# Two-layer encoder: gated WKV recurrence, then cached stick-breaking attention

A Trainium2 kernel in Tile, and a series of changes to it. Each change is traced through the code, then its result is given.

The kernel runs layer A, a chunked WKV recurrence over 16 head pairs, and then layer B, attention over 16 heads with a key and value cache. Most work is written as small closures that `at(t, fn, *args)` files in an agenda at `t`, plus any offset that the table `SHIFT`, left out here, holds for it; the traces give `t` alone. `flush` sorts the agenda by time, and that sorted order is the order in which the code issues the instructions of the closures. TensorE computes projections and chunk products into PSUM pools such as `mmp` and `aux`, ScalarE copies and applies table functions, VectorE does most of the elementwise work, and SP moves tiles to DRAM scratch such as `rca_d`, `mz_d` and `y_d` and back. High-precision products split each operand into a high and a low F32R part. Tile derives the semaphores from the reads and writes of each tile, and a tag's `bufs` limits how many of its tiles are live at once.

## The inputs

The reference program's inputs, by name, type and shape:

~~~text
x_prompt: float32 [1, 512, 1024]
x_sample: float32 [1, 32, 1024]
cache_k: float32 [1, 128, 16, 128]
cache_v: float32 [1, 128, 16, 128]
state_wkv: float32 [1, 1, 32, 64, 64]
state_shift: float32 [1, 1, 1024]
c_prompt: float32 [1, 1024]
c_sample: float32 [1, 1024]
a_norm_g: float32 [1, 1024]
a_ada_w: float32 [1, 1024, 3072]
a_ada_b: float32 [1, 3072]
a_w_in: float32 [1, 1024, 8192]
a_mu_in: float32 [1, 4, 1024]
a_mu_w: float32 [1, 1024]
a_mu_a: float32 [1, 1024]
a_w0: float32 [1, 2048]
a_w1: float32 [1, 1024, 64]
a_w2: float32 [1, 64, 2048]
a_a0: float32 [1, 2048]
a_a1: float32 [1, 1024, 64]
a_a2: float32 [1, 64, 2048]
a_k_k: float32 [1, 2048]
a_k_a: float32 [1, 2048]
a_r_k: float32 [1, 32, 64]
a_ln_g: float32 [1, 2048]
a_ln_b: float32 [1, 2048]
a_w_out: float32 [1, 2048, 1024]
kv_norm_g: float32 [1024]
kv_w: float32 [1024, 4096]
k_gain: float32 [128]
b_norm_g: float32 [1, 1024]
b_ada_w: float32 [1, 1024, 3072]
b_ada_b: float32 [1, 3072]
b_w_in: float32 [1, 1024, 4096]
b_q_gain: float32 [1, 128]
b_w_out: float32 [1, 2048, 1024]
~~~

## The kernel

This version passes the check below. Parts that the changes do not touch are left out, as marked.

~~~python
from contextlib import ExitStack
import numpy as np
import concourse.bass as bass
import concourse.tile as tile
from concourse import mybir
from concourse.masks import make_identity
from concourse._compat import with_exitstack
F32 = mybir.dt.float32
F32R = mybir.dt.float32r
BF16 = mybir.dt.bfloat16
AF = mybir.ActivationFunctionType
ALU = mybir.AluOpType
PSUM = bass.MemoryType.PSUM
DRAM = bass.MemoryType.DRAM
P = 128
D = 1024
E = 2048
NK = D // P
NE = E // P
SEQ = 512
DEC = 32
T = SEQ + DEC
HT = T // 2
C = 64
NCH = 9
TP = NCH * C
KAPPA = float(np.exp(-0.5))
RMS_EPS = 1e-6
GN_EPS = 64e-5
L2_EPS = 1e-12
BIG = -1.0e30
SHIFT = {
# ... lines 33 to 77 left out
def bc(ap, shape):
    return ap.broadcast_to(shape)
@with_exitstack
def tile_encoder(ctx: ExitStack, tc: tile.TileContext, i, o):
    nc = tc.nc
    V, A, G, TE, SY = nc.vector, nc.scalar, nc.gpsimd, nc.tensor, nc.sync
    const = ctx.enter_context(tc.tile_pool(name="const", bufs=1))
    wp = ctx.enter_context(tc.tile_pool(name="wp", bufs=2))
    dram = ctx.enter_context(tc.tile_pool(name="dram", bufs=1, space=DRAM))
    mmp = ctx.enter_context(tc.tile_pool(name="mmp", bufs=2, space=PSUM))
    aux = ctx.enter_context(tc.tile_pool(name="aux", bufs=3, space=PSUM))
    def auxt():
        return aux.tile([P, 512], F32, tag="aux", name="aux")
    manual_on = [True]
    def table():
        act = A.preload_act_table_set("natural_log_exp_and_others")
        if not manual_on[0]:
            tc.keep_in_program_order(act)
    ident = const.tile([P, P], F32, name="ident")
    make_identity(nc, ident)
    identb = const.tile([P, P], BF16, name="identb")
    V.tensor_copy(identb, ident)
    ones = const.tile([P, P], F32, name="ones")
    G.memset(ones, 1.0)
    blk = const.tile([P, P], F32, name="blk")
# ... lines 103 to 105 left out
    cen = const.tile([P, P], F32, name="cen")
    V.scalar_tensor_tensor(cen, blk, -1.0 / 64, ident, ALU.mult, ALU.add)
    epsl2 = const.tile([P, 1], F32, name="epsl2")
    G.memset(epsl2, L2_EPS)
    epsrms = const.tile([P, 1], F32, name="epsrms")
    G.memset(epsrms, RMS_EPS)
    epsgn = const.tile([P, 1], F32, name="epsgn")
    G.memset(epsgn, GN_EPS)
    cmask = const.tile([P, 2, C], F32, name="cmask")
# ... lines 115 to 123 left out
    xp = ctx.enter_context(tc.tile_pool(name="xp", bufs=4, reuse_waits="tile"))
    p1a_cm = tc.tile_pool(name="p1a", bufs=1, reuse_waits="tile")
    p1a = p1a_cm.__enter__()
    tc.swap_default_side()
    p1b_cm = tc.tile_pool(name="p1b", bufs=1, reuse_waits="tile")
    p1b = p1b_cm.__enter__()
    tc.swap_default_side()
    chp_cm = tc.tile_pool(name="chp", bufs=2, space=PSUM)
    chp = chp_cm.__enter__()
    yp_cm = tc.tile_pool(name="yp", bufs=1, space=PSUM)
    yp = yp_cm.__enter__()
    def xtile(dt=F32R):
        return xp.tile([P, NK, T], dt, tag="x", name="x")
    vecs = {}
    vrows = {}
    def rows_load(names, tag):
        t = p1b.tile([P, P], F32, tag="vrow" + tag[-1], name="vrow" + tag)
# ... lines 141 to 145 left out
    def rows_turn(tag):
# ... lines 147 to 149 left out
        out = const.tile([P, rows], F32, name="vec" + tag)
# ... lines 151 to 155 left out
    def v8(ap):
        return ap.rearrange("o (k p) -> (o k) p", p=P)
    def ada_mm(ps, k, wt, gn):
        for j in range(gn):
            TE.matmul(ps[32 * j:32 * j + 2, :], cT[:, k, :], wt[:, j * 512:(j + 1) * 512],
                      start=k == 0, stop=k == NK - 1, tile_position=(0, 32 * j))
# ... lines 162 to 170 left out
    def modulation(ada_t, g, tag):
        s1 = const.tile([P, NK, 2], F32, name="s1" + tag)
# ... lines 173 to 177 left out
    AHEAD = 3
    WMORE = 2
    WBUF = 3
    RBUF = 4
    KH = NK // 2
# ... lines 183 to 185 left out
    def wfetch(n, kh):
        raw = wp.tile([P, KH, P], F32, tag="wraw", name="wraw", bufs=RBUF)
        SY.dma_start(raw, wsrc[n][kh * KH * P:(kh + 1) * KH * P].rearrange("(k p) c -> p k c", p=P))
        return raw
    def wsplit(raw):
# ... lines 191 to 194 left out
        hi, lo = (pool.tile([P, KH, P], F32R, tag=f"{nm}{n}", name=nm, bufs=1) for nm in ("whi", "wlo"))
# ... lines 196 to 198 left out
    def wload(n):
        wready[n] = [wsplit(wfetch(n, kh)) for kh in range(2)]
# ... lines 201 to 206 left out
    def proj(xparts, consume, cnt):
# ... lines 208 to 211 left out
        for half in range(2):
            ps = mmp.tile([P, 512], F32, tag="mm", name="mm")
# ... lines 214 to 224 left out
    def cols(w, base, n):
        return w[:, base + n * P:base + (n + 1) * P]
# ... lines 227 to 241 left out
    for n in range(NK):
        wsrc += [cols(b_out[0:D], 0, n), cols(b_out[D:E], 0, n)]
    def split(src, hi, lo):
        A.copy(hi, src)
        V.tensor_tensor(out=lo, in0=src, in1=hi.bitcast(F32), op=ALU.subtract)
    xT_d = dram.tile([P, NK, T], F32, name="xT_d")
    mz_d = dram.tile([P, NK, T], F32, name="mz_d")
    rca_d = dram.tile([NE, P, 3, T], F32, name="rca_d")
    y_d = dram.tile([NE, P, T], F32, name="y_d")
    sz_d = dram.tile([NE, P, T], F32, name="sz_d")
    xm_d = dram.tile([NK, P, T], F32, name="xm_d")
# ... lines 253 to 255 left out
    xall = p1b.tile([P, NK * T], F32, tag="dx", name="xall")
    xtok = [(xall[:, n * D:(n + 1) * D], P) for n in range(4)]
    xtok.append((p1b.tile([DEC, D], F32, tag="lrm", name="xts"), DEC))
# ... lines 259 to 267 left out
    def aw_load(k):
        if k % 2 == 0:
            aw.append(xtile(F32).rearrange("p k t -> p (k t)"))
        SY.dma_start(aw[-1][:, k % 2 * E:(k % 2 + 1) * E], i["a_ada_w"][0][k * P:(k + 1) * P, 0:E])
# ... lines 272 to 276 left out
    lr = p1b.tile([P, NK, P], F32, tag="lr", name="lr")
# ... lines 278 to 280 left out
    pada = yp.tile([P, 512], F32, tag="y", name="pada")
    V.memset(pada, 0.0)
    rows_turn("c")
    cT = const.tile([P, NK, 2], F32, name="cT")
    V.tensor_copy(cT[:, :, 0], vecs["c_p"])
    V.tensor_copy(cT[:, :, 1], vecs["c_s"])
    ss = const.tile([P, 5], F32, name="ss")
    G.memset(ss, 1.0)
    for n, (t, rows) in enumerate(xtok):
        junk = p1a.tile([P, D], F32, tag="sgat", name="junk", bufs=2)
# ... lines 291 to 293 left out
    pss = chp.tile([P, 512], F32, tag="ch", name="pss")
# ... lines 295 to 304 left out
    lrm = p1b.tile([P, NK, P], F32, tag="lrm", name="lrm")
    diag = p1a.tile([P, 5, P], F32, tag="sgat", name="diag", bufs=2)
    rstd = p1a.tile([P, T], F32, tag="rout", name="rstdx", bufs=2)
# ... lines 308 to 316 left out
    h = p1b.tile([P, NK, T], F32, name="h")
# ... lines 318 to 322 left out
    adaA = const.tile([P, 24, 2], F32, name="adaA")
    adaB = const.tile([P, 24, 2], F32, name="adaB")
    for k in range(NK):
        ada_mm(pada, k, aw[k // 2][:, k % 2 * E:(k % 2 + 1) * E], 4)
    ada_turn(pada, adaA, vecs["ada_ab"], p1a.tile([P, 512], F32, tag="sgat", name="adar", bufs=2), 0, 4)
# ... lines 328 to 340 left out
    dx = p1b.tile([P, NK, T], F32, tag="dx", name="dx")
# ... lines 342 to 347 left out
    def mixed(j, k, hi, lo):
        t = p1b.tile([P, T], F32, tag="mixt", name="mixt", bufs=3)
        V.scalar_tensor_tensor(t, dx[:, k, :], vecs["mu"][:, j * NK + k:j * NK + k + 1], h[:, k, :], ALU.mult, ALU.add)
        A.copy(hi[:, k, :], t)
        V.tensor_tensor(out=lo[:, k, :], in0=t, in1=hi[:, k, :].bitcast(F32), op=ALU.subtract)
    def hmod(k):
        A.activation(h[:, k, 0:SEQ], h[:, k, 0:SEQ], AF.Identity, scale=s1A[:, k, 0:1], bias=adaA[:, k, 0:1])
        A.activation(dx[:, k, 0:1], h[:, k, 0:1], AF.Copy, scale=-1.0)
    xr = [p1a.tile([P, NK, T], F32R, name="xr" + n) for n in "hl"]
    low = p1a.tile([P, T], F32, name="low")
    pl, pr = [auxt(), auxt()], [mmp.tile([P, 512], F32, tag="mm", name="mm") for _ in range(2)]
    def quantum_r0(k):
        wh, wl = wready[0][k // KH]
        for half in range(2):
            for n, (a, b) in enumerate(((wh, xr[0]), (wh, xr[1]), (wl, xr[0]))):
                TE.matmul(pr[half][:, :HT], a[:, k % KH, :], b[:, k, halves[half]], start=k + n == 0,
                          stop=k == NK - 1 and n == 2)
    hmod(0)
    for k in range(NK):
        if k + 1 < NK:
            hmod(k + 1)
        V.tensor_tensor(out=dx[:, k, 1:SEQ], in0=h[:, k, 0:SEQ - 1], in1=h[:, k, 1:SEQ], op=ALU.subtract)
        mixed(0, k, *xr)
        for half in range(2):
            for n, (w, x) in enumerate([(lr, h), (lrm, dx)]):
                TE.matmul(pl[half][:, :HT], w[:, k, :], x[:, k, halves[half]], start=n + k == 0,
                          stop=n == 1 and k == NK - 1)
        quantum_r0(k)
    m01 = p1a.tile([P, TP], F32, name="m01")
    G.memset(m01, 1.0)
    G.memset(m01.rearrange("p (c t) -> p c t", t=C)[:, :, 0:1], 0.0)
    pada = yp.tile([P, 512], F32, tag="y", name="pada")
# ... lines 380 to 385 left out
    ada_turn(pada, adaA, vecs["ada_ab"], p1a.tile([P, 512], F32, tag="sgat", name="adar", bufs=2), 16, 2)
    rows_turn("b")
    rows_turn("dc")
    ka1 = const.tile([P, NE], F32, name="ka1")
    V.tensor_scalar(out=ka1, in0=vecs["k_a"], scalar1=-1.0, scalar2=1.0, op0=ALU.mult, op1=ALU.add)
    qg = const.tile([P, 1], F32, name="qg")
    V.tensor_scalar(out=qg, in0=vecs["q_gain"], scalar1=float(P ** -0.5), scalar2=None, op0=ALU.mult)
    qinit = const.tile([108, 11, 32], F32, name="qinit")
    def identity_rows():
        idd = dram.tile([33, 32], F32, name="idd")
# ... lines 396 to 400 left out
    def last_rows():
        hl = p1b.tile([P, 2, NK], F32, name="hl")
# ... lines 403 to 406 left out
        hlT = p1b.tile([16, P], F32, name="hlT")
# ... lines 408 to 411 left out
    def open_a():
        p1b_cm.__exit__(None, None, None)
        tc.swap_default_side()
        pools["A_cm"] = tc.tile_pool(name="wkA", bufs=1, reuse_waits="tile")
        pools["A"] = pools["A_cm"].__enter__()
        tc.swap_default_side()
    def open_b():
# ... lines 419 to 422 left out
        pools["B_cm"] = tc.tile_pool(name="wkB", bufs=1, reuse_waits="tile")
        pools["B"] = pools["B_cm"].__enter__()
    class wk:
        @staticmethod
        def tile(shape, dt, tag, name, bufs=1, of=None):
# ... lines 428 to 431 left out
            return pools["B" if late else "A"].tile(shape, dt, tag=tag, name=name, bufs=bufs)
    def f9(ap):
        return ap.rearrange("p (c t) -> p c t", t=C)
    nd_d = dram.tile([NE, 36, 32, 32], F32, name="nd_d")
    qd_d = dram.tile([NE, 36, 33, 32], F32, name="qd_d")
# ... lines 437 to 440 left out
    def at(t, fn, *args):
        names = fn.__qualname__.split(".<locals>.")[1:]
        name = names[-1]
        alike = name in ("row", "add", "quantum", "x", "u", "s") or (name == "y" and args != (8,))
        key = " ".join([layer[0]] + names + [str(a) for a in args if not alike])
        agenda.append((t + SHIFT.get(key, 0.0), len(agenda), fn, args))
    def flush():
        agenda.sort(key=lambda e: e[:2])
# ... lines 449 to 453 left out
        def load(kh):
            parts[kh] = wfetch(idx, kh)
        def split_w(kh):
            parts[kh] = wsplit(parts[kh])
# ... lines 458 to 460 left out
    def plan_proj(x, idx, t0, t1, evac):
        ps = [None, None]
        def quantum(half, k):
            if k == 0:
                ps[half] = mmp.tile([P, 512], F32, tag="mm", name="mm")
            wh, wl = wready[idx][k // KH]
            xh, xl = x
            s = slice(half * HT, (half + 1) * HT)
            for n, (a, b) in enumerate(((wh, xh), (wh, xl), (wl, xh))):
                TE.matmul(ps[half][:, :HT], a[:, k % KH, :], b[:, k, s], start=k + n == 0,
                          stop=k == NK - 1 and n == 2)
        def done(half):
            evac(half, ps[half][:, :HT], slice(half * HT, (half + 1) * HT))
        dt = (t1 - t0) / (2 * NK)
        for half in range(2):
            for k in range(NK):
                at(t0 + dt * (half * NK + k), quantum, half, k)
            at(t0 + dt * (half + 1) * NK + 0.015, done, half)
    def plan_a(q):
# ... lines 480 to 482 left out
        def load():
            q.rca = wk.tile([P, 3, TP], F32, tag="rca", name="rca")
# ... lines 485 to 488 left out
        def alloc():
            q.ks = wk.tile([P, TP], F32, tag="ks", name="ks")
            G.memset(q.ks[:, T:TP], 0.0)
        at(t0 - 0.5, alloc)
        plan_proj(xk, q.kw, *q.kslot, lambda half, ps, s: A.copy(q.ks[:, s], ps))
        def decays():
            q.gx = wk.tile([P, NCH, C + 1], F32, tag="gx", name="gx")
# ... lines 496 to 498 left out
        def decays2():
            A.activation(q.sg, q.sg, AF.Exp, scale=KAPPA)
            q.gc = wk.tile([P, NCH], F32, tag="gc", name="gc", bufs=4)
# ... lines 502 to 504 left out
        def rscaled():
            V.tensor_tensor(out=q.ar[:, :, 1, :], in0=f9(q.r), in1=q.gx[:, :, 1:C + 1], op=ALU.mult)
        at(t0 + 0.17, rscaled)
        def rate():
            q.k2 = wk.tile([P, TP], F32, tag="k2", name="k2")
            A.activation(q.k2, q.a, AF.Identity, scale=col("k_a"), bias=ka1[:, p:p + 1])
        at(t0 - 0.18, rate)
        def square(half):
            s = halves[half]
            if half == 0:
                q.sq = wk.tile([P, TP], F32, tag="sq", name="sq")
# ... lines 516 to 520 left out
        def norm(half):
            ps[half] = auxt()
            TE.matmul(ps[half][:, :HT], blk, q.sq[:, halves[half]], start=True, stop=True)
# ... lines 524 to 527 left out
        def kkn(half):
            s = halves[half]
            V.scalar_tensor_tensor(q.sq[:, s], q.ks[:, s], col("k_k"), q.sq[:, s], ALU.mult, ALU.mult)
# ... lines 531 to 534 left out
        def ktimes():
            V.tensor_tensor(q.k2, q.ks, q.k2, ALU.mult)
        at(t0 + 0.05, ktimes)
        def keys():
            q.kb = wk.tile([P, NCH, 3, C], F32, tag="kb", name="kb")
            V.tensor_tensor(out=q.kb[:, :, 1, :], in0=f9(q.k2), in1=f9(q.sg), op=ALU.mult)
        at(t0 + 0.075, keys)
        def kka():
            q.kka = q.ks
            V.tensor_tensor(out=q.kka, in0=q.sq, in1=q.a, op=ALU.mult)
        at(t0 + 0.125, kka)
        def kscaled():
            q.ar = wk.tile([P, NCH, 2, C], F32, tag="ar", name="ar", bufs=3, of=q.p)
            V.tensor_tensor(q.ar[:, :, 0, :], f9(q.sq), q.gx[:, :, 0:C], ALU.mult)
        at(t0 + 0.14, kscaled)
        def mb(hd):
            hs = slice(64 * hd, 64 * hd + 64)
            V.scalar_tensor_tensor(q.kb[hs, :, 2 - 2 * hd, :], f9(q.kka)[hs], -1.0, f9(q.sg)[hs], ALU.mult, ALU.mult)
        at(t0 + 0.19, mb, 0)
        at(t0 + 0.215, mb, 1)
        def bonus():
            q.rk = wk.tile([P, T], F32, tag="rk", name="rk", bufs=2, of=q.p)
            V.tensor_tensor(out=q.rk, in0=q.r[:, 0:T], in1=q.k2[:, 0:T], op=ALU.mult)
        at(t0 + 0.32, bonus)
    def plan_lm(q):
        t0 = q.p
        def kw(c, hd):
            return q.kb[64 * hd:64 * hd + 64, c, 1 - hd:3 - hd].rearrange("p a t -> p (a t)")
        pp = {}
        def prod(c):
            if c == 0:
                q.lm = wk.tile([P, 2, NCH, 2, C], F32, tag="lm", name="lm", bufs=3, of=q.p)
# ... lines 567 to 576 left out
        for c in range(NCH):
            at(t0 + 0.29 + 0.03 * c + 0.02 * (c // 4), prod, c)
        for g, (c0, n) in enumerate(((0, 4), (4, 4), (8, 1))):
            tg = t0 + 0.29 + 0.03 * (c0 + n - 1) + 0.02 * g + 0.013
            at(tg, mask, c0, n, 0)
            at(tg + 0.02, mask, c0, n, 1)
        def turn(c):
            if c == 0:
                q.kbt = wk.tile([P, NCH, P], F32, tag="kbt", name="kbt", bufs=3, of=q.p)
# ... lines 586 to 590 left out
        def tcopy(c0, n, hd):
            A.copy(q.kbt[:, c0:c0 + n, 64 * hd:64 * hd + 64],
                   pp["t", hd][:, :n * C].rearrange("p (c f) -> p c f", f=C))
# ... lines 594 to 598 left out
    def plan_b(q):
        t0 = q.p
        nd, qd = nd_d[q.p], qd_d[q.p]
        def nblock(hd, b):
            r0 = 64 * (1 - hd) + 32 * b
            return q.lm[r0:r0 + 32, hd, :, 0, 32 * b:32 * b + 32]
        def store(hd, b):
            m = (2 * hd + b) * NCH
            SY.dma_start(nd[m:m + NCH].rearrange("c s t -> s c t"), nblock(hd, b))
        def fetch(hd, b):
            m = (2 * hd + b) * NCH
            SY.dma_start(nblock(hd, b), qd[m:m + NCH, 0:32].rearrange("c s t -> s c t"))
# ... lines 611 to 614 left out
        def load(g):
            if g == 0:
                q.npt = wk.tile([108, 32, 32], F32, tag="npt", name="npt")
            SY.dma_start(q.npt[36 * g:36 * g + 36], nd)
        def out(g):
            SY.dma_start(qd.rearrange("m (i g) t -> g m i t", g=3)[g], q.qp[36 * g:36 * g + 36])
# ... lines 621 to 623 left out
        def init():
            q.qp = wk.tile([108, 11, 32], F32, tag="qp", name="qp")
            G.tensor_copy(q.qp, qinit)
        at(t0 + 0.78, init)
        def row(j):
            ni, nt = j // 3 + 1, 31 - j
            tmp = wk.tile([108, 11, 32], F32, tag="qtmp", name="qtmp")
# ... lines 631 to 633 left out
        def add(j):
            ni = j // 3 + 1
            G.tensor_tensor(q.qp[:, 0:ni, j + 1:32], q.qp[:, 0:ni, j + 1:32], q.tt, ALU.add)
# ... lines 637 to 640 left out
    def plan_m(q):
# ... lines 642 to 645 left out
        def turn(hd):
            if hd == 0:
                q.mt = wk.tile([P, NCH, 32], F32, tag="mt", name="mt")
# ... lines 649 to 655 left out
        def lcopy(hd):
            A.copy(q.mt[r2(hd)].rearrange("p c t -> p (c t)"), ps[0][r2(hd), :32 * NCH])
# ... lines 658 to 663 left out
        def rcopy(hd):
            A.copy(q.lm[r1(hd), hd, :, 0, 32:64], ps[1][r1(hd), :32 * NCH].rearrange("p (m t) -> p m t", t=32))
# ... lines 666 to 671 left out
    def plan_v(q):
        p, t0 = q.p, q.p + 1
        def evac(half, ps, s):
            if half == 0:
                q.vs = wk.tile([P, C + TP], F32, tag="vs", name="vs", bufs=3, of=q.p)
                G.memset(q.vs[:, 0:C], 0.0)
                G.memset(q.vs[:, C + T:], 0.0)
                q.bv = q.vs[:, C:C + T]
            A.copy(q.bv[:, s], ps)
        plan_proj(xv, q.vw, t0, t0 + 0.5, evac)
        pw = {}
        def turn(w0):
            n = min(4, NCH + 1 - w0)
            if w0 == 0:
                q.vu = wk.tile([P, NCH, 2, C], F32, tag="vu", name="vu", bufs=2)
# ... lines 687 to 690 left out
        def tcopy(w0):
            n = min(4, NCH + 1 - w0)
            pv = pw[w0].rearrange("p (w h f) -> p w h f", h=2, f=C)
            e0 = max(w0, 1)
            A.copy(q.vu[0:64, e0 - 1:w0 + n - 1, 0, :], pv[0:64, e0 - w0:n, 0, :])
            o1 = min(w0 + n, NCH)
# ... lines 697 to 701 left out
        def scaled():
            q.blkr = wk.tile([P, P], F32, tag="blkr", name="blkr")
            A.activation(q.blkr, blk, AF.Copy, scale=vecs["r_k"][:, p:p + 1])
        at(t0 + 0.6, scaled)
        def total(half):
            pb[half] = auxt()
            TE.matmul(pb[half][:, :HT], q.blkr, q.rk[:, half * HT:(half + 1) * HT], start=True, stop=True)
        def times(half):
            s = slice(half * HT, (half + 1) * HT)
            V.tensor_tensor(q.bv[:, s], pb[half][:, :HT], q.bv[:, s], ALU.mult)
# ... lines 712 to 714 left out
        def sload():
            q.sw = wk.tile([64, 2, 64], F32, tag="sw", name="sw")
            SY.dma_start(q.sw, i["state_wkv"][0, 0, 2 * p:2 * p + 2].rearrange("h v k -> v h k"))
        at(t0 + 0.5, sload)
        def sturn():
            pw["s"] = auxt()
            TE.transpose(pw["s"][:, 0:64], q.sw.rearrange("v h k -> v (h k)"), ident[0:64, 0:64])
        def scopy():
            q.s0 = wk.tile([P, 64], F32, tag="s0", name="s0", bufs=2)
            A.copy(q.s0, pw["s"][:, 0:64])
        at(t0 + 0.87, sturn)
        at(t0 + 0.89, scopy)
    T0, TW = -1.98, 0.16
    STEPS = [(0, 8)] + [(c,) for c in range(1, 8)]
    def plan_c(q):
# ... lines 730 to 734 left out
        chank = lambda: chp.tile([P, 512], F32, tag="ch", name="ch")
        def lv(n):
            x = ps["x", n] = chank()
            for j, c in enumerate(STEPS[n]):
                for hd in range(2):
                    TE.matmul(x[us(hd), j * 64:j * 64 + 64], q.lm[hs(hd), hd, c, 0, :], q.vu[hs(hd), c, hd, :],
# ... lines 741 to 747 left out
        def x(n):
# ... lines 749 to 754 left out
            q.xs = wk.tile([P, 2, C], F32, tag="xs", name="xs", bufs=2)
            V.tensor_copy(q.xs[:, 0:m].rearrange("p m t -> p (m t)"), ps["x", n][:, 0:64 * m])
            for c in STEPS[n]:
                if c in state:
                    sg = ps["g", c] = wk.tile([P, 64], F32, tag="sgc", name="sgc", bufs=2)
                    A.activation(sg, state[c], AF.Copy, scale=q.gc[:, c:c + 1])
        def u(n):
            pu = chank()
            m = len(STEPS[n])
            for j, c in enumerate(STEPS[n]):
                for hd in range(2):
                    TE.matmul(pu[us(hd), j * 64:j * 64 + 64], q.lm[us(hd), hd, c, 0, :], q.xs[us(hd), j, :],
# ... lines 767 to 770 left out
        def s(n):
            psn = chank()
            for j, c in enumerate(STEPS[n]):
                for hd in range(2):
                    TE.matmul(psn[hs(hd), j * 64:j * 64 + 64], q.kbt[:, c, hs(hd)], q.vu[:, c, hd, :],
                              start=True, stop=True)
            for j, c in enumerate(STEPS[n]):
                new = wk.tile([P, 64], F32, tag="st", name="st", bufs=6)
# ... lines 779 to 786 left out
        def y(c):
            n = DEC if c == 8 else C
            if c == 0:
                q.yps = yp.tile([P, 512], F32, tag="y", name="y")
# ... lines 791 to 798 left out
            if c == 8:
                q.yr = wk.tile([P, T], F32, tag="yr", name="yr")
# ... lines 801 to 807 left out
        def ycopy():
            A.copy(q.yr[:, 0:SEQ], q.yps)
        at(t0 + 1.005, ycopy)
        def sturn():
            ps["f"] = auxt()
            for n, c in enumerate((8, 9)):
                TE.transpose(ps["f"][0:64, n * P:(n + 1) * P], state[c], ident)
        def sout():
            so = wk.tile([P, HT], F32, tag="ysq", name="ysq")[0:64, 0:2 * P].rearrange("v (s f) -> v s f", s=2)
            A.copy(so.rearrange("v s f -> v (s f)"), ps["f"][0:64, 0:2 * P])
            for n, name in enumerate(("wkv_prompt", "wkv_sample")):
                SY.dma_start(o[name][0, 0, 2 * p:2 * p + 2].rearrange("h v k -> v h k"),
                             so[:, n].rearrange("v (h k) -> v h k", h=2))
        at(t0 + 1.006, sturn)
        at(t0 + 1.02, sout)
    def plan_d(q):
# ... lines 824 to 827 left out
        def center(half):
            ps["c", half] = auxt()
            TE.matmul(ps["c", half][:, :HT], cen, q.yr[:, halves[half]], start=True, stop=True)
        def square(half):
            q.ysq = wk.tile([P, HT], F32, tag="ysq", name="ysq")
            A.activation(q.ysq, ps["c", half][:, :HT], AF.Square)
        def var(half):
            ps["v", half] = auxt()
            TE.matmul(ps["v", half][:, :HT], blk, q.ysq, start=True, stop=True)
        def rsq(half):
            A.activation(q.ysq, ps["v", half][:, :HT], AF.Ln, bias=epsgn, scale=1.0 / 64)
            A.activation(q.ysq, q.ysq, AF.Exp, scale=-0.5)
# ... lines 840 to 850 left out
        def store():
            SY.dma_start(y_d[p], q.yr)
        at(t0 + 0.30, store)
    def plan_decay(p, t):
        st = {}
        sources = list(enumerate(((slice(0, 64), "w0"), (slice(64, 128), "a0"))))
        def load():
            wa = lowk[p // 4] = p1a.tile([P, 4 * P], F32, tag="wa", name="wa", bufs=2)
            SY.dma_start(wa[0:64], i["a_w2"][0][:, p * P:(p + 4) * P])
            SY.dma_start(wa[64:128], i["a_a2"][0][:, p * P:(p + 4) * P])
        def mm(half):
            if half == 0:
                st["t"] = p1a.tile([P, 2, T], F32, tag="sgat", name="sgat", bufs=2)
            s = halves[half]
            ps = [auxt(), auxt()]
            for n, (rows, _) in sources:
                TE.matmul(ps[n][:, :HT], lowk[p // 4][rows, p % 4 * P:(p % 4 + 1) * P], low[rows, s], start=True, stop=True)
            for n, (_, b) in sources:
                A.activation(st["t"][:, n, s], ps[n][:, :HT], AF.Sigmoid, bias=vecs[b][:, p:p + 1])
        def scan():
            V.tensor_tensor_scan(st["t"][:, 0, :], m01[:, 0:T], st["t"][:, 0, :], 0.0, ALU.mult, ALU.add)
        def store():
            SY.dma_start(rca_d[p, :, 1:3, :], st["t"])
        if p % 4 == 0:
            at(t - 0.15, load)
        at(t, mm, 0)
        at(t + 0.03, mm, 1)
        at(t + 0.05, scan)
        at(t + 0.09, store)
    lowk = {}
    def revac(p):
        st = {}
        def evac(half, ps, s):
            if half == 0:
                st["t"] = p1a.tile([P, T], F32, tag="rout", name="rout", bufs=2)
            A.copy(st["t"][:, s], ps)
        def store():
            SY.dma_start(rca_d[p, :, 0, :], st["t"])
        return evac, store
    xk, xv = [], []
    def mix_z(k):
        t = p1b.tile([P, T], F32, tag="mixt", name="mixz", bufs=3)
        V.scalar_tensor_tensor(t, dx[:, k, :], vecs["mu"][:, 3 * NK + k:3 * NK + k + 1], h[:, k, :], ALU.mult, ALU.add)
        SY.dma_start(mz_d[:, k, :], t)
    def mix_kv(j, x, k):
        if k == 0:
            x.extend([xtile(), xtile()])
        mixed(j, k, *x)
    wmore.append(p1a)
    onV[0] = True
    revac_0, rstore_0 = revac(0)
    for half in range(2):
        revac_0(half, pr[half][:, :HT], halves[half])
    at(T0 + 0.05, rstore_0)
    wready[1] = [None, None]
    w1 = raws
    pairs = [Pair() for _ in range(NE)]
    n = NE
    for p in range(2):
        pairs[p].kw = n
        n += 1
    for p in range(NE):
        pairs[p].p = p
        pairs[p].kslot = (p - 0.5, p)
        pairs[p].vw = n
        n += 1
        if p + 2 < NE:
            pairs[p + 2].kw = n
            n += 1
    wnext[0] = wnext[1] = n
    ramp = [(p, T0 + TW * (p - 1), T0 + TW * p) for p in range(1, 11)]
    pairs[0].kslot = (-0.36, -0.1)
    ramp.append((pairs[0].kw, *pairs[0].kslot))
    ramp += [(p, -0.09 + 0.16 * (p - 11), -0.09 + 0.16 * (p - 10)) for p in range(11, 15)]
    pairs[1].kslot = (0.62, 0.9)
    ramp.append((pairs[1].kw, *pairs[1].kslot))
    ramp.append((15, 0.9, 1.0))
    ramp.append((pairs[0].vw, 1.0, 1.5))
    for n, (idx, a, b) in enumerate(ramp):
        if idx < NE:
            evac, store = revac(idx)
            plan_proj(xr, idx, a, b, evac)
            at(b + 0.05, store)
        pa = ramp[max(n - 1, 0)][1] if n else T0 - TW
        pb = ramp[n - 2][1] if n > 1 else T0 - 2 * TW
        parts = wready.setdefault(idx, [None, None])
        def load(parts, idx, kh):
            parts[kh] = wfetch(idx, kh)
        def split_w(parts, kh):
            parts[kh] = wsplit(parts[kh])
# ... lines 941 to 946 left out
    for k in range(NK):
        at(T0 + 0.03 + 0.055 * k, mix_kv, 1, xk, k)
        at(T0 + 0.47 + 0.055 * k, mix_kv, 2, xv, k)
        at(T0 + 0.91 + 0.03 * k, mix_z, k)
    at(T0 + 0.005, identity_rows)
    at(T0 + 0.95, last_rows)
    for p in range(NE):
        plan_decay(p, T0 + 0.02 + 0.16 * p if p < 10 else 0.1 + 0.15 * (p - 10) if p < 13 else 0.71 + 0.09 * (p - 13))
    at(-0.37, table)
    at(0.615, table)
    at(0.96, table)
    at(-0.595, open_a)
    at(1.02, open_b)
    for p, q in enumerate(pairs):
        if p >= 2:
            plan_load(q.kw, p - 0.95)
# ... lines 963 to 966 left out
    def plan_ada():
        st = {}
        def load(n, w, k0, nk, c0, cn):
            t = st[n] = pools["B"].tile([P, 2 * NCH * P], F32, tag=f"lm{1 + n % 2}", name="adaw", bufs=1)
            for k in range(nk):
                SY.dma_start(t[:, k * cn:(k + 1) * cn], w[(k0 + k) * P:(k0 + k + 1) * P, c0:c0 + cn])
        def mm(n, k0, nk, cn):
            if k0 == 0:
                st["ps"] = yp.tile([P, 512], F32, tag="y", name="pada")
# ... lines 976 to 978 left out
        def turn(out, bias, n0, gn):
            ada_turn(st["ps"], out, bias, pools["B"].tile([P, T], F32, tag="yr", name="adar")[:, 0:512], n0, gn)
# ... lines 981 to 992 left out
    T_ADA = plan_ada()
    xz = []
    T3 = 18.02
    g3 = {}
    def open_3a():
        pools["A_cm"].__exit__(None, None, None)
        tc.swap_default_side()
        g3["a_cm"] = tc.tile_pool(name="p3a", bufs=1, reuse_waits="tile")
        g3["a"] = g3["a_cm"].__enter__()
        tc.swap_default_side()
    def open_3b():
        pools["B_cm"].__exit__(None, None, None)
        g3["late"] = ctx.enter_context(tc.tile_pool(name="late", bufs=1, reuse_waits="tile"))
        wmore.append(ctx.enter_context(tc.tile_pool(name="wmore", bufs=WMORE, reuse_waits="tile")))
        wcount[0] = WBUF
        g3["b_cm"] = tc.tile_pool(name="p3b", bufs=1, reuse_waits="tile")
        g3["b"] = g3["b_cm"].__enter__()
    at(T3, open_3a)
    at(T_ADA + 0.03, open_3b)
    def plan_z():
        def fetch(k):
# ... lines 1014 to 1016 left out
        def mixed(k):
            t = xz[1][:, k, :].bitcast(F32)
            A.copy(xz[0][:, k, :], t)
            V.tensor_tensor(out=xz[1][:, k, :], in0=t, in1=xz[0][:, k, :].bitcast(F32), op=ALU.subtract)
        for k in range(NK):
            at(15.01 + 0.01 * k, fetch, k)
            at(15.15 + 0.04 * k, mixed, k)
        sz = []
        def zplace(p):
            if p == 0 and not sz:
                if not z0:
                    z0.append(wk.tile([P, TP], F32, tag="k2", name="z0"))
                return z0[0][:, 0:T]
            if not sz:
                sz.extend([xtile(F32), xtile(F32)])
            return sz[p // 8][:, p % 8, :]
        z0 = []
        def zfetch(idx, parts, kh):
            parts[kh] = wfetch(idx, kh)
        def zsplit(parts, kh):
            parts[kh] = wsplit(parts[kh])
        def keep0():
            sz.extend([xtile(F32), xtile(F32)])
            G.tensor_copy(sz[0][:, 0, :], z0[0][:, 0:T])
        at(16.55, keep0)
        def evac(p, half, ps, s):
            zp = zplace(p)[:, s]
            if p < 8:
                A.copy(zp, ps)
            else:
                A.activation(zp, ps, AF.Sigmoid)
                V.tensor_tensor(zp, ps, zp, ALU.mult)
        slots = [(15.5, 16.0), (16.5, 16.75), (16.75, 17.0)] + [(17 + 0.27 * n, 17.27 + 0.27 * n) for n in range(4)]
        slots += [(18.1 + 0.2 * n, 18.3 + 0.2 * n) for n in range(9)]
        base = wnext[1]
        def ygate(p, step):
            t, zp = yin[p], zplace(p)
            hi, lo = (g3[nm, p // 8][:, p % 8, :] for nm in ("yh", "yl"))
            if step == 0:
                V.tensor_tensor(t, t, zp, ALU.mult)
            elif step == 1:
                A.activation(zp, zp, AF.Sigmoid)
            elif step == 2:
                V.tensor_tensor(t, t, zp, ALU.mult)
            elif step == 3:
                A.copy(hi, t)
            else:
                V.tensor_tensor(out=lo, in0=t, in1=hi.bitcast(F32), op=ALU.subtract)
        yin = {}
        def yload(p):
            if p % 8 == 0:
                for nm in ("yh", "yl"):
                    g3[nm, p // 8] = g3["ab"[p // 8]].tile([P, NK, T], F32R, name=f"{nm}{p // 8}")
            yin[p] = g3["a"].tile([P, T], F32, tag="t3", name="yin", bufs=4)
            SY.dma_start(yin[p], y_d[p])
        for p in range(NE):
            a, b = (15.0, 15.5) if p == 0 else (16.0, 16.5) if p == 1 else slots[p - 1]
            parts = wready[base + p] = [None, None]
            for kh in range(2):
                at(a - 0.12 + 0.1 * kh, zfetch, base + p, parts, kh)
                at(a + (0.4 + 0.38 * kh) * (b - a), zsplit, parts, kh)
            plan_proj(xz, base + p, *slots[p], lambda half, ps, s, p=p: evac(p, half, ps, s))
            if p < 8:
                tg = T3 + 0.36 + 0.1 * p
            else:
                tg = max(T_ADA + 0.12 + 0.07 * (p - 8), slots[p][1] + 0.04)
            at(max(tg - 0.1, T_ADA + 0.04 if p >= 8 else 0), yload, p)
            for n, step in enumerate(range(5) if p < 8 else (0, 3, 4)):
                at(tg + 0.02 * n, ygate, p, step)
# ... lines 1086 to 1094 left out
    chp_cm.__exit__(None, None, None)
    late, p3 = g3["late"], g3["a"]
    yh, yl = [g3["yh", n] for n in range(2)], [g3["yl", n] for n in range(2)]
    def residual(ps, half, s, xin, out, ada_t, k):
        if half == 0:
# ... lines 1100 to 1104 left out
    xm = late.tile([P, NK, T], F32, name="xm")
    ssq = p3.tile([P, T], F32, name="ssq")
    for k in range(NK):
        xin = p3.tile([P, T], F32, tag="t3", name="xin", bufs=4)
        SY.dma_start(xin, xT_d[:, k, :])
        def ofin(half, ps, s):
            residual(ps, half, s, xin, xm[:, k, :], adaA, k)
        proj([(yh[0], yl[0]), (yh[1], yl[1])], ofin, k)
        SY.dma_start(xm_d[k], xm[:, k, :])
        g = vecs["kv_g"][:, k:k + 1]
        if k == 0:
            xkv = [xtile(), xtile()]
        A.activation(xkv[0][:, k, :], xm[:, k, :], AF.Copy, scale=g)
        V.scalar_tensor_tensor(xkv[1][:, k, :], xm[:, k, :], g, xkv[0][:, k, :].bitcast(F32), ALU.mult, ALU.subtract)
        if k == 0:
            A.activation(ssq, xm[:, k, :], AF.Square)
        else:
            t = p3.tile([P, T], F32, tag="t3", name="sqt", bufs=4)
            A.activation(t, xm[:, k, :], AF.Square)
            V.tensor_tensor(ssq, ssq, t, ALU.add)
    rstd = late.tile([P, T], F32, name="rstd")
    xb = [xtile(), xtile()]
    table()
    for half in range(2):
        s = slice(half * HT, (half + 1) * HT)
# ... lines 1130 to 1132 left out
    A.activation(rstd, rstd, AF.Exp, scale=-0.5)
    g3["b_cm"].__exit__(None, None, None)
    g3["a_cm"].__exit__(None, None, None)
    layer[0] = "B"
    atp_cm = tc.tile_pool(name="atp", bufs=3, space=PSUM)
    atp = atp_cm.__enter__()
    tc.swap_default_side()
    p4_cm = tc.tile_pool(name="p4", bufs=1, reuse_waits="tile")
    p4 = p4_cm.__enter__()
    tc.swap_default_side()
    ntri = p4.tile([P, P], F32R, name="ntri")
    nones = p4.tile([P, P], F32R, name="nones")
    ctmp = p4.tile([P, P], F32, tag="ctmp", name="ctmp")
# ... lines 1146 to 1150 left out
    dmask = p4.tile([P, P], BF16, name="dmask")
# ... lines 1152 to 1154 left out
    smask = p4.tile([P, DEC], BF16, name="smask")
# ... lines 1156 to 1160 left out
    kgrow = p4.tile([P, P], F32, name="kgrow")
    SY.dma_start(kgrow, i["k_gain"].rearrange("(o p) -> o p", o=1).broadcast_to([P, P]))
    qkg = p4.tile([P, 1], F32, name="qkg")
    V.tensor_tensor(qkg, qg, vecs["k_gain"], ALU.mult)
    oz = p4.tile([P, NE, T], F32, name="oz")
# ... lines 1166 to 1170 left out
    def turn1(x, pt):
        pt[1] = auxt()
        TE.transpose(pt[1][:, 0:P], x[:, T - P:T], ident)
    def tok(pt, n):
        return pt[0][:, n * P:(n + 1) * P] if n < 4 else pt[1][:, 0:P]
    def keep(t, nm, j):
        SY.dma_start(o[nm + "_prompt"][0, :, j, :].rearrange("(n p) d -> p n d", p=P), t[:, 0:4])
        SY.dma_start(o[nm + "_sample"][0, :, j, :], t[96:128, 4])
    def plan_zb(j, idx, t0, t1):
        st = {}
        def evac(half, ps, s):
            if half == 0:
                st["t"] = p4.tile([P, T], F32, tag="szb", name="szb", bufs=2)
            u = p4.tile([P, HT], F32, tag="nsq", name="sgm", bufs=2)
            A.activation(u, ps, AF.Sigmoid)
            V.tensor_tensor(st["t"][:, s], ps, u, ALU.mult)
        plan_load(idx, t0 - 0.2, 0.1)
        plan_proj(xb, idx, t0, t1, evac)
        def store():
            SY.dma_start(sz_d[j], st["t"])
        at(t1 + 0.05, store)
    def plan_k(q, t0, t1, ts):
        j = q.j
        def evac(half, ps, s):
            if half == 0:
                q.k = p4.tile([P, T], F32, tag="kT", name="kT", bufs=2)
            V.tensor_tensor(q.k[:, s], ps, rstd[:, s], ALU.mult)
# ... lines 1198 to 1200 left out
        def square(n):
            if n == 0:
                q.rk = p4.tile([P, 5], F32, tag="rk", name="rk", bufs=2)
            junk = p4.tile([P, P], F32, tag="junk", name="junk")
            A.activation(junk, tok(pt, n), AF.Square, accum_out=q.rk[:, n:n + 1])
        def rs():
            A.activation(q.rk, q.rk, AF.Ln, bias=epsrms, scale=1.0 / P)
            A.activation(q.rk, q.rk, AF.Exp, scale=-0.5)
        def out(n):
            if n == 0:
                q.kt = p4.tile([P, 5, P], F32, tag="kt", name="kt", bufs=2)
            V.scalar_tensor_tensor(q.kt[:, n], tok(pt, n), q.rk[:, n:n + 1], kgrow, ALU.mult, ALU.mult)
        def tok5():
            turn5(q.k, pt)
        at(ts, tok5)
        def tok1():
            turn1(q.k, pt)
# ... lines 1218 to 1222 left out
        def store():
            keep(q.kt, "k", j)
        at(ts + 0.16, store)
    def plan_v4(q, t0, t1, ts):
        j = q.j
        def evac(half, ps, s):
            if half == 0:
                q.vT = p4.tile([P, T], F32, tag="vT", name="vT", bufs=1)
            V.tensor_tensor(q.vT[:, s], ps, rstd[:, s], ALU.mult)
# ... lines 1232 to 1234 left out
        def out(n):
            if n == 0:
                q.v = p4.tile([P, 5, P], F32, tag="vt", name="vt", bufs=2)
# ... lines 1238 to 1240 left out
        def tok5():
            turn5(q.vT, pt)
        at(ts, tok5)
        def tok1():
            turn1(q.vT, pt)
# ... lines 1246 to 1248 left out
        def store():
            keep(q.v, "v", j)
        at(ts + 0.09, store)
    def plan_q(q, t0, t1):
        j = q.j
        sq, pn, px = [None, None], [None, None], [None, None]
        def cache():
            ck = q.ck0 = p4.tile([P, P], F32, tag="ck", name="ck", bufs=1)
            SY.dma_start(ck, i["cache_k"][0, :, j, :])
            q.cv = p4.tile([P, P], F32, tag="cv", name="cv", bufs=2)
            SY.dma_start(q.cv, i["cache_v"][0, :, j, :])
            q.z = p4.tile([P, T], F32, tag="zT", name="zT", bufs=2)
            SY.dma_start(q.z, sz_d[j])
        at(t0, cache)
        def cturn():
            q.pc = auxt()
            TE.transpose(q.pc[:, 0:P], q.ck0, ident)
        def ccopy():
            q.ck = p4.tile([P, P], F32, tag="ckT", name="ckT", bufs=2)
            A.copy(q.ck, q.pc[:, 0:P])
        at(t0 + 0.2, cturn)
        at(t0 + 0.215, ccopy)
        def square(half, ps, s):
            px[half] = ps
            sq[half] = p4.tile([P, HT], F32, tag="nsq", name="nsq", bufs=2)
# ... lines 1274 to 1276 left out
        def norm(half):
            pn[half] = auxt()
            TE.matmul(pn[half][:, :HT], ones, sq[half], start=True, stop=True)
        def rs(half):
            A.activation(sq[half], pn[half][:, :HT], AF.Ln, bias=epsrms, scale=1.0 / P)
            A.activation(sq[half], sq[half], AF.Exp, scale=-0.5)
        def out(half):
            if half == 0:
                q.q = p4.tile([P, T], F32, tag="qT", name="qT", bufs=1)
                q.qc = p4.tile([P, DEC], F32, tag="qc", name="qc", bufs=1)
# ... lines 1287 to 1295 left out
    def plan_att(q):
# ... lines 1297 to 1303 left out
        att = lambda: atp.tile([P, 512], F32, tag="at", name="at")
# ... lines 1305 to 1314 left out
        def scale(b):
            z[b] = p4.tile([P, 512], F32, tag=f"z{b}", name=f"z{b}", bufs=1)
# ... lines 1317 to 1325 left out
        def soft(b, step):
            w = width[b]
            x = bank[b][:, :w]
            if step == 0:
                A.activation(x, z[b][:, :w], AF.Abs)
            elif step == 1:
                A.activation(x, x, AF.Exp, scale=-1.0)
            elif step == 2:
                A.activation(x, x, AF.Ln, bias=1.0)
            elif step == 3:
                V.scalar_tensor_tensor(x, z[b][:, :w], 0.0, x, ALU.max, ALU.add)
            elif step == 4:
                sph[b] = p4.tile([P, 512], F32R, tag=f"sph{b}", name=f"sph{b}", bufs=1)
                A.copy(sph[b][:, :w], x)
            else:
                spl[b] = p4.tile([P, 512], F32R, tag=f"spl{b}", name=f"spl{b}", bufs=1)
                V.tensor_tensor(out=spl[b][:, :w], in0=x, in1=sph[b][:, :w].bitcast(F32), op=ALU.subtract)
        def tails(b):
            acc[b] = att()
            parts = lambda m: (sph[m], spl[m])
            todo = []
            for n in inbank[b]:
                _, c0, u0, u1, _, later = blocks[n]
                for x in parts(b):
                    todo.append((n, c0, c0 + u1 - u0, ntri, x[:, c0:c0 + u1 - u0]))
                for m in later:
                    bm, cm, v0, v1, _, _ = blocks[m]
                    for x in parts(bm):
                        todo.append((n, c0 + v0 - u0, c0 + u1 - u0, nones, x[:, cm:cm + v1 - v0]))
            for e, (n, a, c, w, x) in enumerate(todo):
                TE.matmul(acc[b][:, a:c], w, x, start=e == 0 or todo[e - 1][0] != n,
                          stop=e == len(todo) - 1 or todo[e + 1][0] != n)
        def add(b):
            V.tensor_tensor(z[b][:, :width[b]], acc[b][:, :width[b]], z[b][:, :width[b]], ALU.add)
        def weigh(b):
            A.activation(z[b][:, :width[b]], z[b][:, :width[b]], AF.Exp)
        for n, b in enumerate((0, 1, 2)):
            at(t0 + 0.12 + 0.04 * n, logits, b)
            at(t0 + 0.155 + 0.045 * n, scale, b)
            for step in range(6):
                at(t0 + 0.185 + 0.07 * n + 0.03 * step, soft, b, step)
        for n, b in enumerate((2, 1, 0)):
            at(t0 + 0.53 + 0.035 * n, tails, b)
            at(t0 + 0.565 + 0.035 * n, add, b)
# ... lines 1370 to 1383 left out
        def gate():
            V.tensor_tensor(oz[:, j, 0:SEQ], out["p"], q.z[:, 0:SEQ], ALU.mult)
        at(t0 + 0.83, gate)
        def sgate():
            V.tensor_tensor(oz[:, j, SEQ:T], out["s"][:, :DEC], q.z[:, SEQ:T], ALU.mult)
        at(t0 + 0.85, sgate)
    def plan_xb():
        st = {}
        def norm(k):
            V.tensor_tensor(xm[:, k, :], xm[:, k, :], rstd, ALU.mult)
        def affine(k):
            t = st[k] = p4.tile([P, T], F32, tag="szb", name="xbt", bufs=2)
# ... lines 1396 to 1399 left out
        def low(k):
            V.tensor_tensor(out=xb[1][:, k, :], in0=st[k], in1=xb[0][:, k, :].bitcast(F32), op=ALU.subtract)
        for k in range(NK):
            at(-4.09 + 0.042 * k, norm, k)
# ... lines 1404 to 1408 left out
    def exp_table():
        A.preload_act_table_set("natural_log_exp_and_others")
    n = base
    third = 1.0 / 3
    zstart = [-3.79 + 0.2155 * j for j in range(NE + 1)]
    for j, q in enumerate(heads):
        q.j = j
        q.kw, q.vw = n, n + 1
# ... lines 1417 to 1422 left out
    wnext[0] = wnext[1] = n
    for j, q in enumerate(heads):
        if j == 0:
            plan_k(q, -4.22, -4.005, -0.32)
# ... lines 1427 to 1436 left out
    def split_oz(j):
        if j % 8 == 0:
            parts[j // 8] = [xtile(), xtile()]
        hi, lo = (x[:, j % 8, :] for x in parts[j // 8])
        A.copy(hi, oz[:, j, :])
        (V if j >= 8 else G).tensor_tensor(out=lo, in0=oz[:, j, :], in1=hi.bitcast(F32), op=ALU.subtract)
    for j in range(NE):
        at(NE - 1 - third + 0.02 + 0.04 * j if j < 8 else NE - 1 + 0.02 + 0.04 * (j - 8) if j < NE - 1 else NE - 1 + 0.88,
# ... lines 1445 to 1456 left out
    for k in range(NK):
        xin = p4.tile([P, T], F32, tag="kT", name="xin", bufs=2)
        SY.dma_start(xin, xm_d[k])
        def ofin(half, ps, s):
            residual(ps, half, s, xin, xin, adaB, k)
        proj([(oh[0], ol[0]), (oh[1], ol[1])], ofin, k)
        yt = p4.tile([P, 5, P], F32, tag="kt", name="yt", bufs=2)
# ... lines 1464 to 1468 left out
_INS = ['x_prompt', 'x_sample', 'cache_k', 'cache_v', 'state_wkv', 'state_shift', 'c_prompt', 'c_sample',
# ... lines 1470 to 1472 left out
_OUTS = [('y_prompt', (1, 512, 1024)), ('y_sample', (1, 32, 1024)), ('k_prompt', (1, 512, 16, 128)),
# ... lines 1474 to 1476 left out
def kernel(**inputs):
# ... lines 1478 to 1484 left out
    for name in _INS:
        a = _np.ascontiguousarray(inputs[name])
        arrays[f"in_{name}_dram"] = a
        ins[name] = nc.dram_tensor(f"in_{name}_dram", a.shape, _mybir.dt.from_np(a.dtype), kind="ExternalInput").ap()
    for n, (name, shape) in enumerate(_OUTS):
        outs[name] = nc.dram_tensor(f"out_{n}_dram", shape, _mybir.dt.float32, kind="ExternalOutput").ap()
# ... lines 1491 to 1495 left out
~~~

## The check

Each version is built for the chip and then run in the instruction-level simulator with its race detector on. The run must end, and the outputs must be finite and agree with the reference within bounds. A version can fail by a data race (a PSUM bank conflict among them), a semaphore race, a deadlock, NaN or inf, wrong values, a read of memory that it has not written, or a refusal by the build. The simulator fills memory that was never written with NaN and refuses most reads of bytes that still belong to an earlier tile. Tile gives a tile its slot at its first write; tiles of one tag take their slots in the order in which the code first writes them, while other ready work may be reordered; a deadlock over slots is found when the kernel is built.

## Change 1, to the kernel above

~~~diff
--- before.py
+++ after.py
@@ -1040,12 +1040,7 @@
             G.tensor_copy(sz[0][:, 0, :], z0[0][:, 0:T])
         at(16.55, keep0)
         def evac(p, half, ps, s):
-            zp = zplace(p)[:, s]
-            if p < 8:
-                A.copy(zp, ps)
-            else:
-                A.activation(zp, ps, AF.Sigmoid)
-                V.tensor_tensor(zp, ps, zp, ALU.mult)
+            A.copy(zplace(p)[:, s], ps)
         slots = [(15.5, 16.0), (16.5, 16.75), (16.75, 17.0)] + [(17 + 0.27 * n, 17.27 + 0.27 * n) for n in range(4)]
         slots += [(18.1 + 0.2 * n, 18.3 + 0.2 * n) for n in range(9)]
         base = wnext[1]
~~~

`evac` in `plan_z` now only copies the projection into `zplace(p)` for every `p`, where it formerly applied the sigmoid and product for `p >= 8`. Two things are to be checked: whether the `ygate` steps run for each `p` multiply `yin[p]` by both z and its sigmoid exactly once, and whether both halves of `zplace(p)` are written before `ygate` reads them.

For `p < 8` the caller places `range(5)`. Step 0 multiplies `t` by z, step 1 replaces `zp` by its `Sigmoid`, and step 2 multiplies `t` by that. The old branch for these `p` was already `A.copy(zp, ps)`, so blocks 0 to 7 still get y · z · sigmoid(z).

For `p >= 8` the caller still places `(0, 3, 4)`. Step 0 multiplies once by `zp`, step 3 runs `A.copy(hi, t)`, and step 4 forms `lo`. Steps 1 and 2 are never placed. The removed `else` branch held the only line that put sigmoid(z) into `zp` for these blocks. Blocks 8 to 15 therefore become y · z, with the sigmoid applied zero times.

As for the halves, `done(1)` is filed at `t1` + 0.015, while `tg` for `p >= 8` is at least `slots[p][1] + 0.04`. For `p = 7` it is 19.08 against 18.315. Both halves are present, so the data are complete but ungated. Half of the contraction in `proj([(yh[0], yl[0]), (yh[1], yl[1])], ofin, k)` is wrong, and `xm` carries it into all of layer B.

Verdict: it gives wrong values.

Result: the version gave wrong values.

~~~text
output 0 (1, 512, 1024): relative error 7.260e-01 (under 2e-2 is asked for); farthest at (0, 294, 863): -11.450339317321777 for 5.307387828826904
output 1 (1, 32, 1024): relative error 7.403e-01 (under 2e-2 is asked for); farthest at (0, 20, 996): -2.577789545059204 for 11.194706916809082
output 2 (1, 512, 16, 128): relative error 4.400e-01 (under 2e-2 is asked for); farthest at (0, 256, 3, 100): 0.5903869867324829 for -1.815586805343628
output 3 (1, 512, 16, 128): relative error 4.391e-01 (under 2e-2 is asked for); farthest at (0, 447, 13, 57): -1.5905812978744507 for 0.7002871632575989
output 4 (1, 1, 32, 64, 64): relative error 6.378e-06 (under 2e-2 is asked for); farthest at (0, 0, 25, 44, 61): -8.236220359802246 for -8.236305236816406
[cut]
~~~

## Change 2, to the kernel above

~~~diff
--- before.py
+++ after.py
@@ -951,10 +951,9 @@
     at(T0 + 0.005, identity_rows)
     at(T0 + 0.95, last_rows)
     for p in range(NE):
-        plan_decay(p, T0 + 0.02 + 0.16 * p if p < 10 else 0.1 + 0.15 * (p - 10) if p < 13 else 0.71 + 0.09 * (p - 13))
+        plan_decay(p, T0 + 0.02 + 0.16 * p if p < 10 else 0.1 + 0.08 * (p - 10))
     at(-0.37, table)
     at(0.615, table)
-    at(0.96, table)
     at(-0.595, open_a)
     at(1.02, open_b)
     for p, q in enumerate(pairs):
@@ -1040,28 +1039,19 @@
             G.tensor_copy(sz[0][:, 0, :], z0[0][:, 0:T])
         at(16.55, keep0)
         def evac(p, half, ps, s):
-            zp = zplace(p)[:, s]
-            if p < 8:
-                A.copy(zp, ps)
-            else:
-                A.activation(zp, ps, AF.Sigmoid)
-                V.tensor_tensor(zp, ps, zp, ALU.mult)
+            A.copy(zplace(p)[:, s], ps)
         slots = [(15.5, 16.0), (16.5, 16.75), (16.75, 17.0)] + [(17 + 0.27 * n, 17.27 + 0.27 * n) for n in range(4)]
         slots += [(18.1 + 0.2 * n, 18.3 + 0.2 * n) for n in range(9)]
         base = wnext[1]
-        def ygate(p, step):
-            t, zp = yin[p], zplace(p)
-            hi, lo = (g3[nm, p // 8][:, p % 8, :] for nm in ("yh", "yl"))
-            if step == 0:
-                V.tensor_tensor(t, t, zp, ALU.mult)
-            elif step == 1:
-                A.activation(zp, zp, AF.Sigmoid)
-            elif step == 2:
-                V.tensor_tensor(t, t, zp, ALU.mult)
-            elif step == 3:
-                A.copy(hi, t)
-            else:
-                V.tensor_tensor(out=lo, in0=t, in1=hi.bitcast(F32), op=ALU.subtract)
+        def ygate(p):
+            t = yin[p]
+            zp = zplace(p)
+            yh, yl = g3["yh", p // 8], g3["yl", p // 8]
+            V.tensor_tensor(t, t, zp, ALU.mult)
+            A.activation(zp, zp, AF.Sigmoid)
+            V.tensor_tensor(t, t, zp, ALU.mult)
+            A.copy(yh[:, p % 8, :], t)
+            V.tensor_tensor(out=yl[:, p % 8, :], in0=t, in1=yh[:, p % 8, :].bitcast(F32), op=ALU.subtract)
         yin = {}
         def yload(p):
             if p % 8 == 0:
@@ -1076,13 +1066,11 @@
                 at(a - 0.12 + 0.1 * kh, zfetch, base + p, parts, kh)
                 at(a + (0.4 + 0.38 * kh) * (b - a), zsplit, parts, kh)
             plan_proj(xz, base + p, *slots[p], lambda half, ps, s, p=p: evac(p, half, ps, s))
-            if p < 8:
-                tg = T3 + 0.36 + 0.1 * p
-            else:
-                tg = max(T_ADA + 0.12 + 0.07 * (p - 8), slots[p][1] + 0.04)
-            at(max(tg - 0.1, T_ADA + 0.04 if p >= 8 else 0), yload, p)
-            for n, step in enumerate(range(5) if p < 8 else (0, 3, 4)):
-                at(tg + 0.02 * n, ygate, p, step)
+            tg = max(T3 + 0.35 + 0.1 * p, slots[p][1] + 0.04, T_ADA + 0.05 if p >= 8 else 0)
+            if p >= 8:
+                tg = max(tg, T_ADA + 0.1 + 0.05 * (p - 8))
+            at(tg - 0.08 if p != 8 else max(tg - 0.08, T_ADA + 0.031), yload, p)
+            at(tg, ygate, p)
         wnext[0] = wnext[1] = base + NE
         return sz
     sz = plan_z()
~~~

The change moves the later `plan_decay` calls earlier, drops the third `table` call, makes `evac` a plain copy and merges the `ygate` steps into one call. Two things are to be checked: whether `evac` and `ygate` together apply the sigmoid gate exactly once for every `p`, and whether `yload` for `p >= 8` runs only after `open_3b` has set `g3["b"]`.

`evac` now writes plain z for all 16 blocks. `ygate(p)` then runs whole: `t` times `zp`, `zp` replaced by its `Sigmoid`, `t` times `zp` again, then the split. The first product reads `zp` before the activation overwrites it, and Tile keeps that write-after-read order across VectorE and ScalarE. Every block gets y · z · sigmoid(z), one sigmoid each. `tg` is at least `slots[p][1] + 0.04`, behind `done(1)` at `slots[p][1]` + 0.015.

`open_3b` is filed at `T_ADA + 0.03`, and `yload` reads `g3["b"]` only where `p % 8 == 0`, at `p = 8`. That `yload` is filed at `max(tg - 0.08, T_ADA + 0.031)`, behind it. For `p = 9` the time is at least `T_ADA` + 0.07. `p = 0` loads at 18.29, after `open_3a` at 18.02.

The last `plan_decay` starts at 0.5, so its final `Sigmoid` at 0.53 precedes the `table` at 0.615. With 0.08 spacing, `store` at t + 0.09 precedes the `mm(0)` that reuses its `sgat` slot at t + 0.16.

Verdict: it passes the check.

Result: the version passed the check.

## Change 3, to the kernel above

~~~diff
--- before.py
+++ after.py
@@ -951,10 +951,10 @@
     at(T0 + 0.005, identity_rows)
     at(T0 + 0.95, last_rows)
     for p in range(NE):
-        plan_decay(p, T0 + 0.02 + 0.16 * p if p < 10 else 0.1 + 0.15 * (p - 10) if p < 13 else 0.71 + 0.09 * (p - 13))
-    at(-0.37, table)
+        plan_decay(p, T0 + 0.02 + 0.1 * p if p < 4 else 0.12 + 0.08 * (p - 4) if p < 10 else 0.71 + 0.04 * (p - 10))
+    at(T0 + 0.45, table)
     at(0.615, table)
-    at(0.96, table)
+    at(0.97, table)
     at(-0.595, open_a)
     at(1.02, open_b)
     for p, q in enumerate(pairs):
~~~

The change redistributes the `plan_decay` start times into three groups, spaced 0.1, 0.08 and 0.04, and moves two `table` calls. Two things are to be checked: whether the two `sgat` slots can be released by `store` for the next `mm(0)` at the 0.04 spacing, and whether the last `plan_decay` accesses to `p1a` tiles are placed before `open_b`.

At 0.04 spacing, `mm(0)` of `p + 2` is filed at t + 0.08 and `store` of `p` at t + 0.09, so the code asks for the `sgat` slot before it issues the DMA that releases it. That store needs only its own `mm(0)`, `mm(1)` and `scan`, filed at t, t + 0.03 and t + 0.05, all ahead. It runs on SP and takes no `aux` bank. While the new activation waits for its slot, the store is ready work and may go first; it waits on nothing that `p + 2` holds, so no circle closes. In the other groups the reuse comes 0.2 or 0.16 later, after the store.

The last start is 0.71 + 0.04 · 5 = 0.91. Its `mm(1)` is at 0.94, `scan` at 0.96 and `store` at 1.00, all before `open_b` at 1.02. `wa` for `p = 12` loads at 0.64, after the group of `p = 4` is last read at 0.39. The `plan_decay` stores to `rca_d` for `p = 4` and up now come between 0.21 and 1.00, while the `load` of pair 4 that reads `rca_d` is filed at 3.42.

The `table` calls at -1.53, 0.615 and 0.97 follow the last `Sigmoid` of each group, at -1.63, 0.55 and 0.94.

Verdict: it passes the check.

Result: the version passed the check.

## Change 4, on top of change 2

~~~diff
--- before.py
+++ after.py
@@ -1039,7 +1039,12 @@
             G.tensor_copy(sz[0][:, 0, :], z0[0][:, 0:T])
         at(16.55, keep0)
         def evac(p, half, ps, s):
-            A.copy(zplace(p)[:, s], ps)
+            zp = zplace(p)[:, s]
+            if p < 8:
+                A.copy(zp, ps)
+            else:
+                A.activation(zp, ps, AF.Sigmoid)
+                V.tensor_tensor(zp, ps, zp, ALU.mult)
         slots = [(15.5, 16.0), (16.5, 16.75), (16.75, 17.0)] + [(17 + 0.27 * n, 17.27 + 0.27 * n) for n in range(4)]
         slots += [(18.1 + 0.2 * n, 18.3 + 0.2 * n) for n in range(9)]
         base = wnext[1]
~~~

For `p >= 8`, `evac` in `plan_z` now writes the projection times its sigmoid into `zplace(p)`, while `p < 8` keeps the plain copy. Two things are to be checked: whether `evac` and `ygate(p)` together apply the sigmoid gate exactly once for `p >= 8`, and whether the `mm` bank behind `ps` stays held until the `V.tensor_tensor` has read it.

For `p >= 8`, `evac` writes sigmoid(z) into `zp` and then multiplies it by `ps`, leaving g = z · sigmoid(z). `ygate(p)` in the version it starts from has no branch on `p`. It multiplies `t` by `zp`, runs `A.activation(zp, zp, AF.Sigmoid)`, and multiplies `t` by `zp` again. That routine expects plain z.

With g in place of z, the first product already gives y · z · sigmoid(z), the complete gate. The activation then forms sigmoid(g), and the second product multiplies by it. Blocks 8 to 15 end as y · g · sigmoid(g), gated a second time; for z near 0 the extra factor is about one half. Blocks 0 to 7 keep the copy and stay right.

The bank behind `ps` has two readers, the activation and the `V.tensor_tensor`. Tile's release of the tile depends on all accessors, so neither of the two `mm` slots is reused early; the only PSUM input of that product is `ps`. The bank holds, but half of `yh` and `yl` is wrong, and `proj` spreads it into `xm` and layer B.

Verdict: it gives wrong values.

Result: the version gave wrong values.

~~~text
output 0 (1, 512, 1024): relative error 2.447e-01 (under 2e-2 is asked for); farthest at (0, 155, 425): 1.3259823322296143 for -6.446375846862793
output 1 (1, 32, 1024): relative error 2.607e-01 (under 2e-2 is asked for); farthest at (0, 21, 758): -12.856443405151367 for -7.394021511077881
output 2 (1, 512, 16, 128): relative error 1.265e-01 (under 2e-2 is asked for); farthest at (0, 323, 0, 79): 0.5687405467033386 for -0.2282799780368805
output 3 (1, 512, 16, 128): relative error 1.263e-01 (under 2e-2 is asked for); farthest at (0, 186, 12, 17): -0.08301572501659393 for -0.741632878780365
output 4 (1, 1, 32, 64, 64): relative error 6.378e-06 (under 2e-2 is asked for); farthest at (0, 0, 25, 44, 61): -8.236220359802246 for -8.236305236816406
[cut]
~~~

## Change 5, on top of change 2

~~~diff
--- before.py
+++ after.py
@@ -945,9 +945,9 @@
                 at(pb + 0.02 + 0.06 * kh, load, parts, idx, kh)
             at(pa + (0.03 + 0.5 * kh) * min(0.16, a - pa), split_w, parts, kh)
     for k in range(NK):
-        at(T0 + 0.03 + 0.055 * k, mix_kv, 1, xk, k)
-        at(T0 + 0.47 + 0.055 * k, mix_kv, 2, xv, k)
-        at(T0 + 0.91 + 0.03 * k, mix_z, k)
+        at(T0 + 0.03 + 0.04 * k, mix_kv, 1, xk, k)
+        at(T0 + 0.36 + 0.04 * k, mix_kv, 2, xv, k)
+        at(T0 + 0.69 + 0.03 * k, mix_z, k)
     at(T0 + 0.005, identity_rows)
     at(T0 + 0.95, last_rows)
     for p in range(NE):
~~~

The change shortens the spacing of the two `mix_kv` series and starts the second series and `mix_z` earlier. Two things are to be checked: whether the `x` slots for `xk` and `xv` are first written in an order that earlier holders can release, and whether the three `mixt` slots are freed by their readers in time for the closer `mixed` and `mix_z` writes.

`xp` has `bufs=4` for tag `x`, and `xk` and `xv` take two tiles each. The `aw` tiles that used the tag before are read by `ada_mm(pada, k, aw[k // 2]...)` in a loop whose code stands ahead of the agenda. `xk` is first written at `T0 + 0.03`, unchanged, and `xv` at `T0 + 0.36`. The last `xk` item is at `T0` + 0.31, so the order stays `xk`, then `xv`. The earliest reader of `xk` is the slot at -0.36, while `xk` is complete at -1.67; `xv` is complete at -1.34, and its first projection starts at 1.0.

Each `mixt` tile is written by VectorE and read inside the same call: by `A.copy` and a `V.tensor_tensor` in `mixed`, or by the `SY.dma_start` in `mix_z`. The tile three calls later takes its slot after those readers have been issued, whatever the spacing, and Tile makes its write wait for them. No reader depends on a later `mixt` tile.

The last `mix_z` is at `T0` + 0.90 = -1.08, before `open_a` closes `p1b` at -0.595.

Verdict: it passes the check.

Result: the version passed the check.

## Change 6, to the kernel above

~~~diff
--- before.py
+++ after.py
@@ -951,10 +951,9 @@
     at(T0 + 0.005, identity_rows)
     at(T0 + 0.95, last_rows)
     for p in range(NE):
-        plan_decay(p, T0 + 0.02 + 0.16 * p if p < 10 else 0.1 + 0.15 * (p - 10) if p < 13 else 0.71 + 0.09 * (p - 13))
+        plan_decay(p, T0 + 0.02 + 0.16 * p if p < 10 else 0.1 + 0.08 * (p - 10))
     at(-0.37, table)
     at(0.615, table)
-    at(0.96, table)
     at(-0.595, open_a)
     at(1.02, open_b)
     for p, q in enumerate(pairs):
~~~

The change starts `plan_decay` for `p` from 11 up earlier, at a uniform 0.08 spacing, and removes the `table` call at 0.96. Two things are to be checked: whether every later `Exp` or `Ln` still finds its table set active after the last `Sigmoid` of `plan_decay`, and whether the two-slot `sgat` and `wa` tiles are released before their slots are rewritten.

`mm` is the only part of `plan_decay` that uses `AF.Sigmoid`. The last start is now 0.1 + 0.08 · 5 = 0.5, so its `mm(1)` is at 0.53, ahead of the `table` call kept at 0.615. No `plan_decay` activation follows that call, so the removed one at 0.96 has no sigmoid switch left to undo. The Trainium skill's page on ScalarE activation LUTs also says that a compiler pass puts a load before every activation that needs one; `table` only chooses when a load is made and which set it loads.

`sgat` has two slots. `store` is filed at t + 0.09, and the `mm(0)` that reuses the slot comes two starts later, at t + 0.16, so the reader is issued first. Between `p = 9` at -0.52 and `p = 11` at 0.18 the gap is wider.

`wa` also has two slots. The load for `p = 12` is at 0.26 - 0.15 = 0.11 and reuses the slot of the group 4 to 7, last read by `mm(1)` of `p = 7` at -0.81. The group 8 to 11, read until 0.21, keeps the other slot.

Verdict: it passes the check.

Result: the version passed the check.
